# Semaphore numbering for the MoE expert loop: initial credits on gu_read, sgT_sb and y_sb, with the zeroing of the MoE buffers split per buffer

A Trainium2 kernel in raw Bass, reviewed for correctness before it was run.

## The reference

~~~python
import math
import jax, jax.numpy as jnp
from jax import lax
import numpy as np
D_MODEL = 1024
BATCH = 1
SEQ = 256
DEPTH = 1
HEAD_DIM = 64
N_HEADS_MIX = D_MODEL // HEAD_DIM
N_FOX = N_HEADS_MIX // 2
N_MOBA = N_HEADS_MIX - N_FOX
FOX_W = N_FOX * HEAD_DIM
MOBA_W = N_MOBA * HEAD_DIM
IN_COLS = 3 * FOX_W + N_FOX + 3 * MOBA_W
FOX_Q_BLOCK = 128
MOBA_BLOCK = 256
MOBA_TOPK = 3
MOBA_Q_CHUNK = 16
N_BUCKETS = 32
MAX_DISTANCE = 128
N_MEM = 256
N_CROSS_HEADS = 4
CROSS_HEAD_DIM = D_MODEL // N_CROSS_HEADS
N_EXPERTS = 32
TOP_K = 4
D_EXPERT = D_MODEL
SWIGLU_LIMIT = 7.0
SWIGLU_ALPHA = 1.702
EXPERT_BLOCK = 128
DEEPNORM_ALPHA = (2 * DEPTH) ** 0.25
DEEPNORM_BETA = (8 * DEPTH) ** -0.25
LN_EPS = 1e-5
kernel_name = "fox_moba_hymba_deepnorm_moe"
def layer_norm(x, g, b):
    x32 = x.astype(jnp.float32)
    mu = jnp.mean(x32, axis=-1, keepdims=True)
    var = jnp.mean(jnp.square(x32 - mu), axis=-1, keepdims=True)
    y = (x32 - mu) * lax.rsqrt(var + LN_EPS)
    return (y * g.astype(jnp.float32) + b.astype(jnp.float32)).astype(x.dtype)
def split_heads(t, n_heads, head_dim):
    B, S, _ = t.shape
    return t.reshape(B, S, n_heads, head_dim).transpose(0, 2, 1, 3)
def merge_heads(t):
    B, H, S, d = t.shape
    return t.transpose(0, 2, 1, 3).reshape(B, S, H * d)
def t5_bucket(dist):
    max_exact = N_BUCKETS // 2
    n = jnp.maximum(dist, 0)
    nf = jnp.maximum(n, 1).astype(jnp.float32)
    large = max_exact + (jnp.log(nf / max_exact) / math.log(MAX_DISTANCE / max_exact)
                         * (N_BUCKETS - max_exact)).astype(jnp.int32)
    large = jnp.minimum(large, N_BUCKETS - 1)
    return jnp.where(n < max_exact, n, large)
def fox_attention(q, k, v, log_f):
    B, H, S, d = q.shape
    c = jnp.cumsum(log_f, axis=-1)
    scale = d ** -0.5
    kpos = jnp.arange(S)
    def block(i):
        start = i * FOX_Q_BLOCK
        qb = lax.dynamic_slice_in_dim(q, start, FOX_Q_BLOCK, axis=2)
        cb = lax.dynamic_slice_in_dim(c, start, FOX_Q_BLOCK, axis=2)
        qpos = start + jnp.arange(FOX_Q_BLOCK)
        logits = jnp.einsum('bhqd,bhkd->bhqk', qb, k,
                            preferred_element_type=jnp.float32) * scale
        logits = logits + cb[..., :, None] - c[..., None, :]
        logits = jnp.where(kpos[None, :] <= qpos[:, None], logits, -jnp.inf)
        p = jax.nn.softmax(logits, axis=-1)
        return jnp.einsum('bhqk,bhkd->bhqd', p.astype(v.dtype), v)
    out = lax.map(block, jnp.arange(S // FOX_Q_BLOCK))
    return jnp.moveaxis(out, 0, 2).reshape(B, H, S, d)
def moba_attention(q, k, v, rel_bias):
    B, H, S, d = q.shape
    nblk = -(-S // MOBA_BLOCK)
    pad = nblk * MOBA_BLOCK - S
    kp = jnp.pad(k, ((0, 0), (0, 0), (0, pad), (0, 0)))
    vp = jnp.pad(v, ((0, 0), (0, 0), (0, pad), (0, 0)))
    kb = kp.reshape(B, H, nblk, MOBA_BLOCK, d)
    vb = vp.reshape(B, H, nblk, MOBA_BLOCK, d)
    kmean = jnp.mean(kb.astype(jnp.float32), axis=3)
    n_sel = min(MOBA_TOPK, nblk)
    scale = d ** -0.5
    bias_tab = rel_bias.T.astype(jnp.float32)
    bidx = jnp.arange(B)[:, None, None, None]
    hidx = jnp.arange(H)[None, :, None, None]
    hidx5 = jnp.arange(H)[None, :, None, None, None]
    offs = jnp.arange(MOBA_BLOCK)
    def chunk(ci):
        start = ci * MOBA_Q_CHUNK
        qc = lax.dynamic_slice_in_dim(q, start, MOBA_Q_CHUNK, axis=2)
        qpos = start + jnp.arange(MOBA_Q_CHUNK)
        own = start // MOBA_BLOCK
        gate = jnp.einsum('bhcd,bhnd->bhcn', qc.astype(jnp.float32), kmean)
        gate = jnp.where(jnp.arange(nblk) < own, gate, -jnp.inf)
        gval, sel = lax.top_k(gate, n_sel)
        sel_ok = gval > -jnp.inf
        ks = kb[bidx, hidx, sel]
        vs = vb[bidx, hidx, sel]
        lg_sel = jnp.einsum('bhcd,bhcnkd->bhcnk', qc, ks,
                            preferred_element_type=jnp.float32) * scale
        dist_sel = qpos[None, None, :, None, None] - (sel[..., None] * MOBA_BLOCK + offs)
        lg_sel = lg_sel + bias_tab[hidx5, t5_bucket(dist_sel)]
        lg_sel = jnp.where(sel_ok[..., None], lg_sel, -jnp.inf)
        k_own = lax.dynamic_slice_in_dim(kp, own * MOBA_BLOCK, MOBA_BLOCK, axis=2)
        v_own = lax.dynamic_slice_in_dim(vp, own * MOBA_BLOCK, MOBA_BLOCK, axis=2)
        lg_own = jnp.einsum('bhcd,bhkd->bhck', qc, k_own,
                            preferred_element_type=jnp.float32) * scale
        dist_own = qpos[:, None] - (own * MOBA_BLOCK + offs)[None, :]
        lg_own = lg_own + bias_tab[:, t5_bucket(dist_own)][None]
        lg_own = jnp.where(dist_own >= 0, lg_own, -jnp.inf)
        logits = jnp.concatenate(
            [lg_sel.reshape(B, H, MOBA_Q_CHUNK, n_sel * MOBA_BLOCK), lg_own], axis=-1)
        p = jax.nn.softmax(logits, axis=-1).astype(v.dtype)
        p_sel = p[..., :n_sel * MOBA_BLOCK].reshape(B, H, MOBA_Q_CHUNK, n_sel, MOBA_BLOCK)
        p_own = p[..., n_sel * MOBA_BLOCK:]
        return (jnp.einsum('bhcnk,bhcnkd->bhcd', p_sel, vs)
                + jnp.einsum('bhck,bhkd->bhcd', p_own, v_own))
    out = lax.map(chunk, jnp.arange(S // MOBA_Q_CHUNK))
    return jnp.moveaxis(out, 0, 2).reshape(B, H, S, d)
def hybrid_mixer(x, w_in, b_forget, w_out, rel_bias):
    proj = jnp.einsum('bsd,de->bse', x, w_in)
    cuts = [FOX_W, 2 * FOX_W, 3 * FOX_W, 3 * FOX_W + N_FOX,
            3 * FOX_W + N_FOX + MOBA_W, 3 * FOX_W + N_FOX + 2 * MOBA_W]
    q_f, k_f, v_f, f_logit, q_m, k_m, v_m = jnp.split(proj, cuts, axis=-1)
    log_f = jax.nn.log_sigmoid((f_logit + b_forget).astype(jnp.float32))
    log_f = log_f.transpose(0, 2, 1)
    o_f = fox_attention(split_heads(q_f, N_FOX, HEAD_DIM), split_heads(k_f, N_FOX, HEAD_DIM),
                        split_heads(v_f, N_FOX, HEAD_DIM), log_f)
    o_m = moba_attention(split_heads(q_m, N_MOBA, HEAD_DIM), split_heads(k_m, N_MOBA, HEAD_DIM),
                         split_heads(v_m, N_MOBA, HEAD_DIM), rel_bias)
    o = merge_heads(jnp.concatenate([o_f, o_m.astype(o_f.dtype)], axis=1))
    return jnp.einsum('bse,ed->bsd', o, w_out)
def memory_cross_attention(x, mem, w_q, w_k, w_v, w_o):
    q = split_heads(jnp.einsum('bsd,de->bse', x, w_q), N_CROSS_HEADS, CROSS_HEAD_DIM)
    k = split_heads(jnp.einsum('bmd,de->bme', mem, w_k), N_CROSS_HEADS, CROSS_HEAD_DIM)
    v = split_heads(jnp.einsum('bmd,de->bme', mem, w_v), N_CROSS_HEADS, CROSS_HEAD_DIM)
    logits = jnp.einsum('bhsd,bhmd->bhsm', q, k,
                        preferred_element_type=jnp.float32) * CROSS_HEAD_DIM ** -0.5
    p = jax.nn.softmax(logits, axis=-1).astype(v.dtype)
    o = merge_heads(jnp.einsum('bhsm,bhmd->bhsd', p, v))
    return jnp.einsum('bse,ed->bsd', o, w_o)
def moe_ffn(x, w_router, b_router, w_gate_up, b_gate_up, w_down, b_down):
    B, S, D = x.shape
    T = B * S
    TK = T * TOP_K
    xt = x.reshape(T, D)
    logits = (xt @ w_router + b_router).astype(jnp.float32)
    top_val, top_idx = lax.top_k(logits, TOP_K)
    gates = jax.nn.softmax(top_val, axis=-1)
    e_flat = top_idx.reshape(-1)
    order = jnp.argsort(e_flat)
    e_sorted = e_flat[order]
    counts = jnp.zeros((N_EXPERTS,), jnp.int32).at[e_flat].add(1)
    padded = ((counts + EXPERT_BLOCK - 1) // EXPERT_BLOCK) * EXPERT_BLOCK
    start = jnp.cumsum(counts) - counts
    pend = jnp.cumsum(padded)
    pstart = pend - padded
    rank = jnp.arange(TK, dtype=jnp.int32) - start[e_sorted]
    dest = jnp.zeros((TK,), jnp.int32).at[order].set(pstart[e_sorted] + rank)
    n_blocks = -(-TK // EXPERT_BLOCK) + N_EXPERTS
    n_pad = n_blocks * EXPERT_BLOCK
    slot_token = jnp.full((n_pad,), T, jnp.int32).at[dest].set(
        jnp.arange(TK, dtype=jnp.int32) // TOP_K)
    x_pad = jnp.concatenate([xt, jnp.zeros((1, D), xt.dtype)], axis=0)
    xs = x_pad[slot_token].reshape(n_blocks, EXPERT_BLOCK, D)
    block_expert = jnp.minimum(
        jnp.searchsorted(pend, jnp.arange(n_blocks, dtype=jnp.int32) * EXPERT_BLOCK, side='right'),
        N_EXPERTS - 1)
    def expert_block(args):
        xb, e = args
        h = xb @ w_gate_up[e] + b_gate_up[e]
        g, u = h[:, :D_EXPERT], h[:, D_EXPERT:]
        g = jnp.minimum(g, SWIGLU_LIMIT)
        u = jnp.clip(u, -SWIGLU_LIMIT, SWIGLU_LIMIT)
        glu = g * jax.nn.sigmoid(g * SWIGLU_ALPHA)
        return ((u + 1.0) * glu) @ w_down[e] + b_down[e]
    ys = lax.map(expert_block, (xs, block_expert)).reshape(n_pad, D)
    y = jnp.einsum('tkd,tk->td', ys[dest].reshape(T, TOP_K, D), gates.astype(ys.dtype))
    return y.reshape(B, S, D)
def setup_inputs(seed: int = 0) -> dict:
    key = jax.random.key(seed)
    ks = jax.random.split(key, 24)
    D, L, F, E = D_MODEL, DEPTH, D_EXPERT, N_EXPERTS
    beta = DEEPNORM_BETA
    def nrm(k, shape, scale):
        return jax.random.normal(k, shape, jnp.float32) * scale
    col_scale = jnp.concatenate([
        jnp.ones((2 * FOX_W,), jnp.float32), jnp.full((FOX_W,), beta, jnp.float32),
        jnp.ones((N_FOX + 2 * MOBA_W,), jnp.float32), jnp.full((MOBA_W,), beta, jnp.float32)])
    return {
        "x": nrm(ks[0], (BATCH, SEQ, D), 1.0),
        "mem": nrm(ks[1], (BATCH, N_MEM, D), 1.0),
        "w_in": nrm(ks[2], (L, D, IN_COLS), D ** -0.5) * col_scale,
        "b_forget": 3.0 + nrm(ks[3], (L, N_FOX), 1.0),
        "w_mix_out": nrm(ks[4], (L, D, D), beta * D ** -0.5),
        "rel_bias": nrm(ks[5], (N_BUCKETS, N_MOBA), 0.5),
        "ln1_g": 1.0 + nrm(ks[6], (L, D), 0.02),
        "ln1_b": nrm(ks[7], (L, D), 0.02),
        "w_cq": nrm(ks[8], (L, D, D), D ** -0.5),
        "w_ck": nrm(ks[9], (L, D, D), D ** -0.5),
        "w_cv": nrm(ks[10], (L, D, D), beta * D ** -0.5),
        "w_co": nrm(ks[11], (L, D, D), beta * D ** -0.5),
        "ln2_g": 1.0 + nrm(ks[12], (L, D), 0.02),
        "ln2_b": nrm(ks[13], (L, D), 0.02),
        "w_router": nrm(ks[14], (L, D, E), D ** -0.5),
        "b_router": nrm(ks[15], (L, E), 0.01),
        "w_gate_up": nrm(ks[16], (L, E, D, 2 * F), beta * D ** -0.5),
        "b_gate_up": nrm(ks[17], (L, E, 2 * F), 0.01),
        "w_down": nrm(ks[18], (L, E, F, D), beta * F ** -0.5),
        "b_down": nrm(ks[19], (L, E, D), 0.01),
        "ln3_g": 1.0 + nrm(ks[20], (L, D), 0.02),
        "ln3_b": nrm(ks[21], (L, D), 0.02),
    }
def reference(x, mem, w_in, b_forget, w_mix_out, rel_bias, ln1_g, ln1_b,
              w_cq, w_ck, w_cv, w_co, ln2_g, ln2_b,
              w_router, b_router, w_gate_up, b_gate_up, w_down, b_down,
              ln3_g, ln3_b):
    for l in range(DEPTH):
        h = hybrid_mixer(x, w_in[l], b_forget[l], w_mix_out[l], rel_bias)
        x = layer_norm(DEEPNORM_ALPHA * x + h, ln1_g[l], ln1_b[l])
        h = memory_cross_attention(x, mem, w_cq[l], w_ck[l], w_cv[l], w_co[l])
        x = layer_norm(DEEPNORM_ALPHA * x + h, ln2_g[l], ln2_b[l])
        h = moe_ffn(x, w_router[l], b_router[l], w_gate_up[l], b_gate_up[l],
                    w_down[l], b_down[l])
        x = layer_norm(DEEPNORM_ALPHA * x + h, ln3_g[l], ln3_b[l])
    return x
_drawn_inputs = setup_inputs
def setup_inputs(seed=0):
    import zlib
    import numpy as np
    out = dict(_drawn_inputs(seed))
    spreads = {}
    factors = {'rel_bias': 2.713,
     'b_router': 20.811,
     'b_gate_up': 26.391,
     'b_down': 8.0,
     'ln3_g': 8.725,
     'ln3_b': 8.12}
    for name, (base, spread) in spreads.items():
        noise = np.random.default_rng([zlib.crc32(name.encode()), seed]).standard_normal(out[name].shape)
        drawn = base * np.exp(spread * noise) if base else spread * noise
        out[name] = __import__('jax').numpy.asarray(drawn.astype(out[name].dtype))
    for name, factor in factors.items():
        out[name] = (out[name] * factor).astype(out[name].dtype)
    return out
~~~

## The kernel before

This version passed the check below.

Parts that the change does not touch are left out, as marked.

~~~python
import math
from contextlib import ExitStack
import numpy as np
import concourse.bass as bass
from concourse import mybir
P = 128
D = 1024
T = 256
TT = T // P
KD = D // P
HD = 64
NFOX = 8
NMOBA = 8
NH = NFOX + NMOBA
FW = NFOX * HD
NMEM = 256
NCH = 4
CHD = D // NCH
NE = 32
F = D
TOPK = 4
LIMIT = 7.0
SW_ALPHA = 1.702
ALPHA = 2.0 ** 0.25
EPS = 1e-5
NEG = -1e30
HALF = 512
CAP = 64
NBUCKETS, MAXDIST = 32, 128
XB = T // CAP - 1
NQ = NE * XB
MAXX = (T * TOPK) // CAP
NSTEP = NE + MAXX + 2
C_ID = 0
C_AID = C_ID + P
C_TRI = C_AID + P
C_ONE = C_TRI + P
C_STR = C_ONE + P
C_SEL = C_STR + P
C_MASK = C_SEL + P
# ... lines 41 to 43 left out
C_EID = C_IO32 + NE
C_BLK = C_EID + 1
C_EPS = C_BLK + 1
NCONST = C_EPS + 1
GROUPS = ["qf", "kf", "vf", "qm", "km", "vm", "ck0", "ck1", "cv0", "cv1",
          "wo0", "wo1", "cq0", "cq1", "co0", "co1"]
GSLOTS = 6
CH = 12
GUC = 8
# ... lines 53 to 111 left out
def hybrid_layer(nc, x, mem, w_in, b_forget, w_mix_out, rel_bias, ln1_g, ln1_b, w_cq, w_ck, w_cv, w_co,
# ... lines 113 to 115 left out
    ALU = mybir.AluOpType
    ACT = mybir.ActivationFunctionType
    AX = mybir.AxisListType.X
    JOB = prefix_jobs()
    NJOB = len(JOB)
    ctx = ExitStack()
    with ctx:
        ctx.enter_context(nc.allow_non_contiguous_dma("rows of weights, skewed and broadcast rows"))
        def sb(name, shape, dt=f32):
            return ctx.enter_context(nc.sbuf_tensor(name, shape, dt))
        def sem(name):
            return ctx.enter_context(nc.semaphore(name))
        ring = sb("ring", [P, CH, 2048])
        K = sb("K", [P, NCONST])
# ... lines 130 to 136 left out
        kcT = sb("kcT", [P, KD, NMEM])
        vc = sb("vc", [P, 2, D])
        L = sb("L", [P, 4, 512])
        PT = sb("PT", [P, 2, 512])
# ... lines 141 to 160 left out
        M = sb("M", [P, TT, NE])
        E = sb("E", [P, TT, NE])
        gsum = sb("gsum", [P, TT, 2])
        RK = sb("RK", [P, TT, NSTEP])
        GT = sb("GT", [P, TT, NSTEP])
        SEL = sb("SEL", [P, NSTEP])
# ... lines 167 to 175 left out
        S = after[:, 896:1152].rearrange("p (t c) -> p t c", t=TT)
        Sg = after[:, 1152:1408].rearrange("p (t c) -> p t c", t=TT)
        SgT = after[:, 1408:1664]
        bsel = after[:, 1664:1792].rearrange("p (i c) -> p i c", i=2)
        fz = PT[0:NFOX, :, :].rearrange("p a b -> p (a b)").rearrange("p (i t) -> p i t", i=4)
# ... lines 181 to 189 left out
        bgu = kcT[:, :, :].rearrange("p k m -> p (k m)")
        bdn = vc[:, 0, :]
        ysb = vc[:, 1, :]
        Xg = reg_k[:, 0:1024]
        gbuf = reg_k[:, 1024:1536]
# ... lines 195 to 200 left out
        bank = [ctx.enter_context(nc.psum_tensor(f"bank{b}", [P, HALF], f32)) for b in range(8)]
        gate_ps, up_ps, xy_ps, tr_ps = bank[0], bank[1], bank[2], bank[3]
        acc = [[bank[4], bank[5]], [bank[6], bank[7]]]
        t5_dram = nc.dram_tensor("t5_rows", (NMOBA, 3 * P), f32).ap()
# ... lines 205 to 243 left out
        tables_ready = sem("tables_ready")
        moe_zeroed = sem("moe_zeroed")
        chunk_in = [sem(f"chunk_in{c}") for c in range(CH)]
        chunks_used = sem("chunks_used")
# ... lines 248 to 253 left out
        xgTa_sb, xgTb_sb = sem("xgTa_sb"), sem("xgTb_sb")
        gu_done, gu_read = sem("gu_done"), sem("gu_read")
        g_ready, sig_ready, gs_ready, h_ready = sem("g_ready"), sem("sig_ready"), sem("gs_ready"), sem("h_ready")
        hT_done, hT_sb = sem("hT_done"), sem("hT_sb")
        y_done, y_sb = sem("y_done"), sem("y_sb")
        sgT_done, sgT_sb = sem("sgT_done"), sem("sgT_sb")
        scattered = sem("scattered")
        stored = sem("stored")
# ... lines 262 to 283 left out
        FOX_BASE = {"qf": 0, "kf": FW, "vf": 2 * FW}
        MOBA_BASE = 3 * FW + NFOX
        MOBA = {"qm": MOBA_BASE, "km": MOBA_BASE + FW, "vm": MOBA_BASE + 2 * FW}
# ... lines 287 to 296 left out
                w = w_gate_up[0][bass.ds(e, 1), c * P:(c + 1) * P, :]
                return w.rearrange("o p n -> (o p) n")
            w = w_down[0][bass.ds(e, 1), (c - GUC) * 2 * P:(c - GUC + 1) * 2 * P, :]
            return w.rearrange("o (j p) n -> p (o j) n", p=P)
        def chunk_tile(c):
            return ring[:, c, :] if c < GUC else ring[:, c, :].rearrange("p (j n) -> p j n", j=2)
        block = ctx.enter_context(nc.Block())
        @block.sync
        def _(sp):
            for n, g in enumerate(GROUPS):
                if n >= GSLOTS:
                    wait_filled(sp, (GROUPS[n - GSLOTS], 1))
                sp.dma_start(group_tile(g), group_source(g)).then_inc(group_in[n % GSLOTS], 16)
            def load_chunk(e, c):
                sp.dma_start(chunk_tile(c), chunk_source(e, c)).then_inc(chunk_in[c], 16)
            for n in range(len(GROUPS) - GSLOTS, len(GROUPS)):
                wait_filled(sp, (GROUPS[n], 1))
                for c in (2 * (n % GSLOTS), 2 * (n % GSLOTS) + 1):
                    load_chunk(0, c)
            def wait_used(c, n):
                if c == GUC - 1:
                    sp.wait_ge(gu_done, n)
                elif c == CH - 1:
                    sp.wait_ge(y_done, n)
                else:
                    counted = c + 1 if c < GUC else c
                    sp.wait_ge(chunks_used, n * (CH - 2) + (counted - (CH - 2)))
            with sp.Fori(1, NE) as n:
                for c in range(CH):
                    wait_used(c, n)
                    load_chunk(n, c)
            sp.wait_ge(tables_ready, 1)
            pairs = sp.value_load(ctl[0:1, MAXX:MAXX + 1], min_val=0, max_val=MAXX // 2)
            with sp.If(pairs > 0):
                with sp.Fori(0, pairs * 2) as m:
                    e = sp.value_load(ctl[0:1, bass.ds(m, 1)], min_val=0, max_val=NE - 1)
                    for c in range(CH):
                        wait_used(c, m + NE)
                        load_chunk(e, c)
            for tt in range(TT):
                sp.wait_ge(ln_out, 2 * TT + tt + 1)
                sp.dma_start(out[0, tt * P:(tt + 1) * P, :], x_nat[:, tt, :]).then_inc(stored, 16)
            sp.wait_ge(stored, 16 * TT)
        @block.gpsimd
        def _(pool):
            nc.gpsimd.memset(c8[:, :], 0.0)
            nc.gpsimd.memset(RK[:, :, :], 0.0)
            nc.gpsimd.memset(GT[:, :, :], 0.0)
            nc.gpsimd.memset(SEL[:, :], 0.0).then_inc(zeroed, 1)
            def normalise(h, wid):
                pool.wait_ge(rsum_ready, h + 1)
                for tt, (a, b) in enumerate(wid):
                    last = nc.gpsimd.tensor_scalar(L[:, h % 4, a:b], L[:, h % 4, a:b],
                                                   rsums[:, h, tt:tt + 1], None, ALU.mult)
                last.then_inc(probs_ready, 1)
            def ln_bias(i, dst):
                pool.wait_ge(ln_in[i], 32)
                for tt in range(TT):
                    pool.wait_ge(gained, TT * i + tt + 1)
                    nc.gpsimd.tensor_tensor(dst[:, tt, :], dst[:, tt, :], lnb[:, :], ALU.add).then_inc(ln_out, 1)
            for h in range(NH):
                normalise(h, [(0, P), (P, 3 * P)])
            ln_bias(0, x1)
            for h in range(NH, NH + NCH):
                normalise(h, [(0, 256), (256, 512)])
            wait_filled(pool, ("co", NCH - 1))
            nc.gpsimd.memset(bgu, 0.0)
            nc.gpsimd.memset(SgT, 0.0)
            nc.gpsimd.memset(vc[:, :, :], 0.0).then_inc(moe_zeroed, 1)
            ln_bias(1, x2)
        @block.scalar
        def _(act):
            steps = [0]
            def chain(ins):
                steps[0] += 1
                ins.then_inc(act_step, 1)
                act.wait_ge(act_step, steps[0])
            act.dma_start(x_nat[:, :, :], x[0].rearrange("(t p) d -> p t d", p=P)).then_inc(x_in, 16)
            act.dma_start(K[:, :], consts).then_inc(const_in, 16)
            act.dma_start(mem_nat, mem[0].rearrange("(t p) d -> p t d", p=P)).then_inc(mem_in, 16)
            act.dma_start(wf[:, :, :], w_in[0][:, 3 * FW:3 * FW + NFOX].rearrange("(k p) n -> p k n", p=P)).then_inc(wf_in, 16)
            act.dma_start(bf[:, :], b_forget[0].rearrange("(h o) -> h o", o=1)).then_inc(wf_in, 16)
            act.wait_ge(rel_one, 1)
            act.dma_start(rel1[0:NBUCKETS, :], rel_bias).then_inc(rel_in, 16)
            for i, v in enumerate((ln1_g, ln1_b, ln2_g, ln2_b)):
                act.dma_start(lncol[:, i, :], v[0].rearrange("(k p) -> p k", p=P)).then_inc(lncol_in, 16)
            act.dma_start(wr[:, :, :], w_router[0].rearrange("(k p) n -> p k n", p=P)).then_inc(router_in, 16)
            act.dma_start(brow[:, :], b_router.to_broadcast([P, NE])).then_inc(router_in, 16)
            def load_ln(i, g, b):
                act.dma_start(lng[:, :], g.to_broadcast([P, D])).then_inc(ln_in[i], 16)
                act.dma_start(lnb[:, :], b.to_broadcast([P, D])).then_inc(ln_in[i], 16)
            def copy(name, dst, src=None, scale=1.0):
                wait_filled(act, name)
                evac(nc.scalar.activation(dst, B(name)[:, :] if src is None else src, ACT.Copy, scale=scale), name)
            def copy_q(name, i, scale):
                wait_filled(act, name)
                v = B(name)[:, :].rearrange("p (i t) -> p i t", i=2)
                nc.scalar.activation(qpad[0:64, i:i + 2, 0, :], v[0:64], ACT.Copy, scale=scale)
                evac(nc.scalar.activation(qpad[64:128, i:i + 2, 1, :], v[64:128], ACT.Copy, scale=scale), name)
            for j in (0, 2):
                copy(("xT", j), reg_b[:, 2 * j:2 * j + 2, :], B(("xT", j))[:, :].rearrange("p (a t) -> p a t", a=2))
            for j in (0, 2):
                copy(("mT", j), reg_c[:, 2 * j:2 * j + 2, :], B(("mT", j))[:, :].rearrange("p (a t) -> p a t", a=2))
            copy(("t5", 0), t5row[:, :], B(("t5", 0))[0:NMOBA, 0:3 * P])
            act.wait_ge(evacuated[JOB[("t5", 0)] % 8], JOB[("t5", 0)] // 8 + 1)
            act.dma_start(t5_dram, t5row[:, :]).then_inc(t5_stored, 16)
            act.wait_ge(t5_stored, 16)
            for j in range(4):
                wait_filled(act, ("mT", j))
            act.dma_start(t5t, bass.AP(t5_dram.tensor, t5_dram.offset, [[1, P], [3 * P, NMOBA], [1, 2 * P]])).then_inc(t5_in, 16)
            act.wait_ge(fz_ready, 1)
            chain(nc.scalar.activation(fz[:, 2, :], fz[:, 1, :], ACT.Exp, scale=-1.0))
            nc.scalar.activation(fz[:, 3, :], fz[:, 2, :], ACT.Ln, bias=1.0).then_inc(fl_ready, 1)
            copy_q(("qf", 0), 0, HD ** -0.5)
            copy_q(("qf", 1), 2, HD ** -0.5)
            copy(("vf", 0), reg_v[:, 0, 0:HALF])
            copy_q(("qm", 0), 4, HD ** -0.5)
            copy_q(("qm", 1), 6, HD ** -0.5)
            copy(("vm", 0), reg_v[:, 0, HALF:D])
            for g in range(2):
                for i in range(2):
                    copy((f"cv{g}", i), vc[:, i, g * HALF:(g + 1) * HALF])
            def exps(h, wid, src=None):
                act.wait_ge(logits_max, h + 1)
                for tt, (a, b) in enumerate(wid):
                    s = L[:, h % 4, a:b] if src is None else src[:, a:b]
                    last = nc.scalar.activation(L[:, h % 4, a:b], s, ACT.Exp, bias=negmax[:, h, tt:tt + 1],
                                                accum_out=psums[:, h, tt:tt + 1])
                return last
            for s in range(NH + 3):
                if s < NH:
                    exps(s, [(0, P), (P, 3 * P)]).then_inc(exp_done, 1)
                if 0 <= s - 2 < NH:
                    h = s - 2
                    if h >= 2:
                        if h % 2:
# ... lines 433 to 459 left out
            for s in range(NCH + 2):
# ... lines 461 to 469 left out
                if 0 <= s - 2 < NCH:
                    h = s - 2
                    copy(("co", h), reg_c[:, 2 * h:2 * h + 2, :], B(("co", h))[:, :].rearrange("p (a t) -> p a t", a=2))
            act.wait_ge(moe_zeroed, 1)
            act.dma_start(bgu[0:NE, :], b_gate_up[0]).then_inc(bgu_in, 16)
            act.dma_start(bdn[0:NE, :], b_down[0]).then_inc(bdn_in, 16)
            for tt in range(TT):
                std(1, tt)
# ... lines 478 to 497 left out
            def pair(p):
                for i in range(2):
                    act.wait_ge(g_ready, p * 2 + (i + 1))
                    nc.scalar.activation(sig, gbuf, ACT.Sigmoid, scale=SW_ALPHA).then_inc(sig_ready, 1)
                    if i == 0:
                        act.wait_ge(sgT_done, p + 1)
                        act.wait_ge(scattered, p + 1)
                        nc.scalar.activation(SgT[:, :], tr_ps[:, 0:T], ACT.Copy).then_inc(sgT_sb, 1)
                    else:
                        evac_xg(0, p + 2)
# ... lines 508 to 515 left out
            act.wait_ge(tables_ready, 1)
            extra = act.value_load(ctl[0:1, MAXX:MAXX + 1], min_val=0, max_val=MAXX // 2)
            with act.If(extra > 0):
                with act.Fori(NE // 2, extra + NE // 2) as p:
                    pair(p)
            for tt in range(TT):
                std(2, tt)
        @block.vector
        def _(dve):
# ... lines 525 to 684 left out
                                                      op0=ALU.mult, op1=ALU.mult, accum_out=gsum[:, tt, 0:1])
            chain(last)
            chain(nc.vector.reciprocal(gsum[:, :, 1], gsum[:, :, 0]))
            for tt in range(TT):
                nc.vector.tensor_scalar(GT[:, tt, 0:NE], E[:, tt, :], gsum[:, tt, 1:2], None, ALU.mult)
            name = ("rank", 0)
            wait_filled(dve, name)
            chain(nc.vector.tensor_copy(SEL[:, 0:NE], K[:, C_ID:C_ID + NE]))
            evac(nc.vector.tensor_tensor(RK[:, :, 0:NE], B(name)[:, 0:TT * NE].rearrange("p (a e) -> p a e", a=TT),
                                         M[:, :, :], ALU.mult), name)
            wait_evacuated(dve, name)
            for b in range(XB):
                nc.vector.tensor_copy(rep[:, 0, :, b * NE:(b + 1) * NE], RK[:, :, 0:NE])
                last = nc.vector.tensor_copy(rep[:, 1, :, b * NE:(b + 1) * NE], GT[:, :, 0:NE])
            last.then_inc(rep_ready, 1)
            for j in range(2):
                copy(("tabT", j), repT[:, j, :], B(("tabT", j))[0:NQ, 0:T])
            wait_evacuated(dve, ("tabT", 0))
            chain(nc.vector.tensor_reduce(out=cand[:, 0:1], in_=repT[:, 0, :], op=ALU.max, axis=AX))
            chain(nc.vector.tensor_scalar(repT[:, 0, :], repT[:, 0, :], K[0:NQ, C_BLK:C_BLK + 1], None, ALU.subtract))
            nc.vector.tensor_scalar(cand[:, 1:2], cand[:, 0:1], K[0:NQ, C_BLK:C_BLK + 1], None, ALU.is_gt).then_inc(cand_ready, 1)
            dve.wait_ge(cand_ready, 1)
            name = ("pos", 0)
            wait_filled(dve, name)
            evac(nc.vector.tensor_copy(cand[:, 2:3], B(name)[0:NQ, 0:1]), name)
            wait_evacuated(dve, name)
            nc.vector.tensor_scalar(Pq[:, :], K[0:NQ, C_IO32:C_IO32 + MAXX], cand[:, 2:3], cand[:, 1:2],
                                    ALU.is_equal, ALU.mult).then_inc(pq_ready, 1)
            name = ("over", 0)
            wait_filled(dve, name)
            ov = B(name)
            for tt in range(TT):
                nc.vector.tensor_copy(RK[:, tt, NE:NE + MAXX], ov[:, tt * MAXX:(tt + 1) * MAXX])
                nc.vector.tensor_copy(GT[:, tt, NE:NE + MAXX], ov[:, (2 + tt) * MAXX:(3 + tt) * MAXX])
            nc.vector.tensor_copy(SEL[:, NE:NE + MAXX], ov[:, 4 * MAXX:5 * MAXX])
            nc.vector.tensor_copy(ctl[:, 0:MAXX], ov[0:1, 5 * MAXX:6 * MAXX])
            nc.vector.tensor_scalar(ctl[:, MAXX:MAXX + 1], ov[0:1, 6 * MAXX:6 * MAXX + 1], 0.5, 0.25,
                                    ALU.mult, ALU.add).then_inc(tables_ready, 1)
            dve.wait_ge(tables_ready, 1)
            io64 = K[:, C_IO64:C_IO64 + CAP]
            def places(dst, p, gates):
                for i in range(2):
                    for tt in range(TT):
                        rk = RK[:, tt, bass.ds(p * 2 + i, 1)]
                        if gates:
                            last = nc.vector.tensor_scalar(dst[:, tt, i * CAP:(i + 1) * CAP], io64, rk,
                                                           GT[:, tt, bass.ds(p * 2 + i, 1)], ALU.is_equal, ALU.mult)
                        else:
                            last = nc.vector.tensor_scalar(dst[:, tt, i * CAP:(i + 1) * CAP], io64, rk, None, ALU.is_equal)
                return last
            def select(i, step):
                nc.vector.tensor_copy(bsel[:, i, :], SEL[:, bass.ds(step, 1)].to_broadcast([P, CAP])).then_inc(bsel_ready, 1)
            places(S, 0, False).then_inc(s_ready, 1)
            for i in range(2):
                select(i, i)
            places(Sg, 0, True).then_inc(sg_ready, 1)
            def pair(p):
                for i in range(2):
                    n1 = p * 2 + (i + 1)
                    dve.wait_ge(gu_done, n1)
                    nc.vector.tensor_scalar(gbuf, gate_ps[:, :], LIMIT, None, ALU.min).then_inc(g_ready, 1)
                    nc.vector.tensor_scalar(ubuf, up_ps[:, :], LIMIT, -LIMIT, ALU.min, ALU.max).then_inc(gu_read, 1)
                    select(i, p * 2 + (i + 2))
                    dve.wait_ge(sig_ready, n1)
                    dve.wait_ge(g_ready, n1)
                    nc.vector.tensor_tensor(gs, gbuf, sig, ALU.mult).then_inc(gs_ready, 1)
                    dve.wait_ge(gs_ready, n1)
                    dve.wait_ge(gu_read, n1)
                    nc.vector.scalar_tensor_tensor(out=hbuf, in0=ubuf, scalar=1.0, in1=gs,
                                                   op0=ALU.add, op1=ALU.mult).then_inc(h_ready, 1)
                    if i == 0:
                        places(S, p + 1, False).then_inc(s_ready, 1)
                    else:
                        places(Sg, p + 1, True).then_inc(sg_ready, 1)
                    dve.wait_ge(y_done, n1)
                    rows = slice(i * CAP, (i + 1) * CAP)
                    nc.vector.tensor_copy(ysb[rows, 0:HALF], xy_ps[0:CAP, :])
                    nc.vector.tensor_copy(ysb[rows, HALF:D], xy_ps[CAP:P, :]).then_inc(y_sb, 1)
            with dve.Fori(0, NE // 2) as p:
                pair(p)
            extra = dve.value_load(ctl[0:1, MAXX:MAXX + 1], min_val=0, max_val=MAXX // 2)
            with dve.If(extra > 0):
                with dve.Fori(NE // 2, extra + NE // 2) as p:
                    pair(p)
            dve.wait_ge(scattered, extra + (NE // 2 + 1))
            for tt in range(TT):
                for half in range(2):
                    last = nc.vector.bn_stats(stats[:, 2, tt, half, :], acc[tt][half][:, :])
                chain(last)
                nc.vector.bn_aggr(mv[:, 2, tt, :], stats[:, 2, tt, :, :].rearrange("p a b -> p (a b)")).then_inc(var_ready, 1)
            dve.wait_ge(ln_in[2], 32)
            for tt in range(TT):
                dve.wait_ge(std_ready, TT * 2 + tt + 1)
                chain(nc.vector.reciprocal(rstd[:, 2, tt, 1:2], rstd[:, 2, tt, 0:1]))
                for half in range(2):
                    last = nc.vector.tensor_scalar(x_nat[:, tt, half * HALF:(half + 1) * HALF], acc[tt][half][:, :],
                                                   mv[:, 2, tt, 0:1], rstd[:, 2, tt, 1:2], ALU.subtract, ALU.mult)
                chain(last)
                chain(nc.vector.tensor_tensor(x_nat[:, tt, :], x_nat[:, tt, :], lng[:, :], ALU.mult))
                nc.vector.tensor_tensor(x_nat[:, tt, :], x_nat[:, tt, :], lnb[:, :], ALU.add).then_inc(ln_out, 1)
        @block.tensor
        def _(pe):
            mm = nc.tensor.matmul
            pe.wait_ge(const_in, 16)
            for src, tag, arrived in ((x_nat, "xT", x_in), (mem_nat, "mT", mem_in)):
                pe.wait_ge(arrived, 16)
                for j in range(4):
                    name = (tag, j)
                    wait_bank(pe, name)
                    for a in range(2):
                        for tt in range(TT):
                            k = 2 * j + a
                            last = nc.tensor.transpose(B(name)[:, a * T + tt * P:a * T + (tt + 1) * P],
                                                       src[:, tt, k * P:(k + 1) * P], ident)
                    fill(last, name)
            pe.wait_ge(rel_in, 16)
            wait_bank(pe, ("t5", 0))
            fill(mm(B(("t5", 0))[0:NMOBA, 0:3 * P], rel1[:, :], K[0:NBUCKETS + 1, C_T5:C_T5 + 3 * P],
                    start=True, stop=True), ("t5", 0))
            pe.wait_ge(wf_in, 32)
            name = ("f", 0)
            wait_bank(pe, name)
            for j in range(4):
                wait_evacuated(pe, ("xT", j))
            for k in range(KD):
                last = mm(B(name)[0:NFOX, 0:T], wf[:, k, :], reg_b[:, k, :], start=(k == 0), stop=(k == KD - 1))
            fill(last, name)
            def columns_out(g, src):
                w = group_tile(g)
                wait_group(pe, g)
                for j in range(2):
                    name = (g, j)
                    wait_bank(pe, name)
                    for a in range(2):
                        c = (2 * j + a) * P
# ... lines 820 to 916 left out
            for s in range(NCH + 2):
# ... lines 918 to 930 left out
                    for m in range(2):
                        for tt in range(TT):
                            last = nc.tensor.transpose(B(name)[:, m * T + tt * P:m * T + (tt + 1) * P],
                                                       L[:, h % 4, tt * NMEM + m * P:tt * NMEM + (m + 1) * P], ident)
                    fill(last, name)
                if 0 <= s - 2 < NCH:
                    h = s - 2
                    name = ("co", h)
                    wait_bank(pe, name)
                    wait_evacuated(pe, ("cpt", h))
                    for a in range(2):
                        for m in range(2):
                            last = mm(B(name)[:, a * T:(a + 1) * T], vc[:, m, h * CHD + a * P:h * CHD + (a + 1) * P],
                                      PT[:, h % 2, m * T:(m + 1) * T], start=(m == 0), stop=(m == 1))
                    fill(last, name)
            for h in range(NCH):
                wait_evacuated(pe, ("co", h))
            for tt in range(TT):
                for g in ("co0", "co1"):
                    tokens_out(g, reg_c, tt)
            transposes("x2T", x2, 1)
            pe.wait_ge(router_in, 32)
            name = ("router", 0)
            wait_bank(pe, name)
            for tt in range(TT):
                for k in range(KD):
                    last = mm(B(name)[:, tt * NE:(tt + 1) * NE], reg_b[:, k, tt * P:(tt + 1) * P], wr[:, k, :],
                              start=(k == 0), stop=(k == KD - 1))
            fill(last, name)
            tri, one = K[:, C_TRI:C_TRI + P], K[:, C_ONE:C_ONE + P]
            name = ("rank", 0)
            wait_bank(pe, name)
            pe.wait_ge(mask_ready, 1)
            mm(B(name)[:, 0:NE], tri, M[:, 0, :], start=True, stop=True)
            mm(B(name)[:, NE:2 * NE], one, M[:, 0, :], start=True, stop=False)
            fill(mm(B(name)[:, NE:2 * NE], tri, M[:, 1, :], start=False, stop=True), name)
            pe.wait_ge(rep_ready, 1)
            for j in range(2):
                name = ("tabT", j)
                wait_bank(pe, name)
                for tt in range(TT):
                    last = nc.tensor.transpose(B(name)[0:NQ, tt * P:(tt + 1) * P], rep[:, j, tt, :], ident)
                fill(last, name)
            name = ("pos", 0)
            wait_bank(pe, name)
            pe.wait_ge(cand_ready, 1)
            fill(mm(B(name)[0:NQ, 0:1], K[0:NQ, C_STR:C_STR + NQ], cand[:, 1:2], start=True, stop=True), name)
            name = ("over", 0)
            wait_bank(pe, name)
            pe.wait_ge(pq_ready, 1)
            wait_evacuated(pe, ("tabT", 1))
            ov = B(name)
            for j in range(2):
                for tt in range(TT):
                    c = (2 * j + tt) * MAXX
                    mm(ov[:, c:c + MAXX], repT[:, j, tt * P:(tt + 1) * P], Pq[:, :], start=True, stop=True)
            mm(ov[:, 4 * MAXX:5 * MAXX], K[0:NQ, C_SEL:C_SEL + P], Pq[:, :], start=True, stop=True)
            mm(ov[0:1, 5 * MAXX:6 * MAXX], K[0:NQ, C_EID:C_EID + 1], Pq[:, :], start=True, stop=True)
            fill(mm(ov[0:1, 6 * MAXX:6 * MAXX + 1], K[0:NQ, C_ONE:C_ONE + 1], cand[:, 1:2], start=True, stop=True), name)
            pe.wait_ge(moe_zeroed, 1)
            pe.wait_ge(bgu_in, 16)
            for b in range(8):
                last_job = max(n for n in JOB.values() if n % 8 == b)
                if last_job == JOB[("over", 0)]:
                    pe.wait_ge(tables_ready, 1)
                else:
                    pe.wait_ge(evacuated[b], last_job // 8 + 1)
            def gather(m):
                pe.wait_ge(s_ready, m)
                for half in range(2):
                    dst = (xy_ps, tr_ps)[half]
                    for tt in range(TT):
                        last = mm(dst[:, :], S[:, tt, :], x2[:, tt, half * HALF:(half + 1) * HALF],
                                  start=(tt == 0), stop=(tt == TT - 1))
                    last.then_inc((xg0_done, xg1_done)[half], 1)
            def transpose_xg(half, m):
                pe.wait_ge((xg0_sb, xg1_sb)[half], m)
                for j in range(4):
                    k = 4 * half + j
                    last = nc.tensor.transpose((xy_ps, tr_ps)[half][:, j * P:(j + 1) * P], Xg[:, k * P:(k + 1) * P], ident)
                last.then_inc((xgTa_done, xgTb_done)[half], 1)
            pe.wait_ge(ln_out, 2 * TT)
            gather(1)
            for tt in range(TT):
                for half in range(2):
                    mm(acc[tt][half][:, :], K[:, C_AID:C_AID + P], x2[:, tt, half * HALF:(half + 1) * HALF],
                       start=True, stop=False, skip_group_check=True)
            for half in range(2):
                transpose_xg(half, 1)
            pe.wait_ge(bdn_in, 16)
            for tt in range(TT):
                for half in range(2):
                    mm(acc[tt][half][:, :], repT[:, 1, tt * P:(tt + 1) * P], bdn[0:NQ, half * HALF:(half + 1) * HALF],
                       start=False, stop=False, skip_group_check=True)
            def scatter():
                for tt in range(TT):
                    for half in range(2):
                        last = mm(acc[tt][half][:, :], SgT[:, tt * P:(tt + 1) * P], ysb[:, half * HALF:(half + 1) * HALF],
                                  start=False, stop=False, skip_group_check=True)
                last.then_inc(scattered, 1)
            def gate_up(p, i):
                n = p * 2 + i
                pe.wait_ge(gu_read, n)
                pe.wait_ge(bsel_ready, n + 1)
                for ps, c0 in ((gate_ps, 0), (up_ps, F)):
                    for half in range(2):
                        c = c0 + half * HALF
                        mm(ps[half * CAP:(half + 1) * CAP, :], bsel[:, i, :], bgu[:, c:c + HALF], start=True, stop=False)
                if i == 0:
                    pe.wait_ge(xgTa_sb, p + 1)
                for k in range(KD):
                    if i == 0 and k == KD // 2:
                        pe.wait_ge(xgTb_sb, p + 1)
                    pe.wait_ge(chunk_in[k], n * 16 + 16)
                    for ps, c0 in ((gate_ps, 0), (up_ps, F)):
                        for half in range(2):
                            c = c0 + half * HALF
                            last = mm(ps[half * CAP:(half + 1) * CAP, :], xgT[:, k, i * CAP:(i + 1) * CAP],
                                      ring[:, k, c:c + HALF], start=False, stop=(k == KD - 1))
                    if k < KD - 1:
                        last.then_inc(chunks_used, 1)
                last.then_inc(gu_done, 1)
            def transpose_h(n1):
                pe.wait_ge(h_ready, n1)
                for j in range(4):
                    last = nc.tensor.transpose(tr_ps[:, j * P:(j + 1) * P], hbuf[:, j * P:(j + 1) * P], ident)
                last.then_inc(hT_done, 1)
            def down(p, n, ks):
                for k in ks:
                    c, j = GUC + k // 2, k % 2
                    if j == 0:
                        pe.wait_ge(chunk_in[c], n * 16 + 16)
                    w = chunk_tile(c)
                    a = (k % 4) * P + (k // 4) * CAP
                    for half in range(2):
                        last = mm(xy_ps[half * CAP:(half + 1) * CAP, :], hT[:, a:a + CAP],
                                  w[:, j, half * HALF:(half + 1) * HALF], start=(k == 0), stop=(k == KD - 1))
                    if j and k < KD - 1:
                        last.then_inc(chunks_used, 1)
                if k == KD - 1:
                    last.then_inc(y_done, 1)
            def pair(p):
                gate_up(p, 0)
                pe.wait_ge(y_sb, p * 2)
                pe.wait_ge(sgT_sb, p)
                scatter()
                pe.wait_ge(sg_ready, p + 1)
                pe.wait_ge(xgTb_sb, p + 1)
                for tt in range(TT):
                    last = nc.tensor.transpose(tr_ps[:, tt * P:(tt + 1) * P], Sg[:, tt, :], ident)
                last.then_inc(sgT_done, 1)
                pe.wait_ge(sgT_sb, p + 1)
                transpose_h(p * 2 + 1)
                pe.wait_ge(hT_sb, p * 2 + 1)
                down(p, p * 2, range(KD))
                gate_up(p, 1)
                pe.wait_ge(y_sb, p * 2 + 1)
                gather(p + 2)
                pe.wait_ge(xg1_sb, p + 2)
                transpose_h(p * 2 + 2)
                transpose_xg(0, p + 2)
                pe.wait_ge(hT_sb, p * 2 + 2)
                pe.wait_ge(xgTa_sb, p + 2)
                down(p, p * 2 + 1, range(KD // 2))
                transpose_xg(1, p + 2)
                down(p, p * 2 + 1, range(KD // 2, KD))
            with pe.Fori(0, NE // 2) as p:
                pair(p)
            pe.wait_ge(tables_ready, 1)
            extra = pe.value_load(ctl[0:1, MAXX:MAXX + 1], min_val=0, max_val=MAXX // 2)
            with pe.If(extra > 0):
                with pe.Fori(NE // 2, extra + NE // 2) as p:
                    pair(p)
            pe.wait_ge(y_sb, extra * 2 + NE)
            pe.wait_ge(sgT_sb, extra + NE // 2)
            scatter()
INS = ["x", "mem", "w_in", "b_forget", "w_mix_out", "rel_bias", "ln1_g", "ln1_b", "w_cq", "w_ck", "w_cv", "w_co",
       "ln2_g", "ln2_b", "w_router", "b_router", "w_gate_up", "b_gate_up", "w_down", "b_down", "ln3_g", "ln3_b"]
def kernel(**inputs):
    import concourse.bacc as bacc
    from concourse.bass_utils import run_bass_kernel_spmd
    nc = bacc.Bacc("TRN2", target_bir_lowering=False, num_devices=1)
    arrays = {f"in_{n}": np.ascontiguousarray(inputs[n]) for n in INS}
    arrays["in_consts"] = constants()
    args = [nc.dram_tensor(n, a.shape, mybir.dt.from_np(a.dtype), kind="ExternalInput").ap() for n, a in arrays.items()]
    out = nc.dram_tensor("out", (1, T, D), mybir.dt.float32, kind="ExternalOutput").ap()
    hybrid_layer(nc, *args, out)
    r = run_bass_kernel_spmd(nc, [arrays], core_ids=[0])
    return r.results[0]["out"]
~~~

## The change

Every buffer that the expert loop on the tensor engine waits for gets a real first increment, so the first trip no longer waits for zero. The pool engine announces the zeroed `SgT` on `sgT_sb` and the zeroed `ysb` on `y_sb`. The tensor engine gives the first credit of `gu_read` itself once all PSUM banks are drained. `moe_zeroed` then covers only `bgu` and `bdn`, so the bias loads can start earlier, and every later wait on the three semaphores moves up by one.

~~~diff
--- before.py
+++ after.py
@@ -360,10 +360,11 @@
             for h in range(NH, NH + NCH):
                 normalise(h, [(0, 256), (256, 512)])
             wait_filled(pool, ("co", NCH - 1))
             nc.gpsimd.memset(bgu, 0.0)
-            nc.gpsimd.memset(SgT, 0.0)
-            nc.gpsimd.memset(vc[:, :, :], 0.0).then_inc(moe_zeroed, 1)
+            nc.gpsimd.memset(bdn, 0.0).then_inc(moe_zeroed, 1)
+            nc.gpsimd.memset(SgT, 0.0).then_inc(sgT_sb, 1)
+            nc.gpsimd.memset(ysb, 0.0).then_inc(y_sb, 1)
             ln_bias(1, x2)
         @block.scalar
         def _(act):
             steps = [0]
@@ -748,9 +749,9 @@
                     dve.wait_ge(sig_ready, n1)
                     dve.wait_ge(g_ready, n1)
                     nc.vector.tensor_tensor(gs, gbuf, sig, ALU.mult).then_inc(gs_ready, 1)
                     dve.wait_ge(gs_ready, n1)
-                    dve.wait_ge(gu_read, n1)
+                    dve.wait_ge(gu_read, p * 2 + (i + 2))
                     nc.vector.scalar_tensor_tensor(out=hbuf, in0=ubuf, scalar=1.0, in1=gs,
                                                    op0=ALU.add, op1=ALU.mult).then_inc(h_ready, 1)
                     if i == 0:
                         places(S, p + 1, False).then_inc(s_ready, 1)
@@ -994,8 +995,9 @@
                 if last_job == JOB[("over", 0)]:
                     pe.wait_ge(tables_ready, 1)
                 else:
                     pe.wait_ge(evacuated[b], last_job // 8 + 1)
+            pe.sem_inc(gu_read, 1)
             def gather(m):
                 pe.wait_ge(s_ready, m)
                 for half in range(2):
                     dst = (xy_ps, tr_ps)[half]
@@ -1029,9 +1031,9 @@
                                   start=False, stop=False, skip_group_check=True)
                 last.then_inc(scattered, 1)
             def gate_up(p, i):
                 n = p * 2 + i
-                pe.wait_ge(gu_read, n)
+                pe.wait_ge(gu_read, n + 1)
                 pe.wait_ge(bsel_ready, n + 1)
                 for ps, c0 in ((gate_ps, 0), (up_ps, F)):
                     for half in range(2):
                         c = c0 + half * HALF
@@ -1070,22 +1072,22 @@
                 if k == KD - 1:
                     last.then_inc(y_done, 1)
             def pair(p):
                 gate_up(p, 0)
-                pe.wait_ge(y_sb, p * 2)
-                pe.wait_ge(sgT_sb, p)
+                pe.wait_ge(y_sb, p * 2 + 1)
+                pe.wait_ge(sgT_sb, p + 1)
                 scatter()
                 pe.wait_ge(sg_ready, p + 1)
                 pe.wait_ge(xgTb_sb, p + 1)
                 for tt in range(TT):
                     last = nc.tensor.transpose(tr_ps[:, tt * P:(tt + 1) * P], Sg[:, tt, :], ident)
                 last.then_inc(sgT_done, 1)
-                pe.wait_ge(sgT_sb, p + 1)
+                pe.wait_ge(sgT_sb, p + 2)
                 transpose_h(p * 2 + 1)
                 pe.wait_ge(hT_sb, p * 2 + 1)
                 down(p, p * 2, range(KD))
                 gate_up(p, 1)
-                pe.wait_ge(y_sb, p * 2 + 1)
+                pe.wait_ge(y_sb, p * 2 + 2)
                 gather(p + 2)
                 pe.wait_ge(xg1_sb, p + 2)
                 transpose_h(p * 2 + 2)
                 transpose_xg(0, p + 2)
@@ -1100,10 +1102,10 @@
             extra = pe.value_load(ctl[0:1, MAXX:MAXX + 1], min_val=0, max_val=MAXX // 2)
             with pe.If(extra > 0):
                 with pe.Fori(NE // 2, extra + NE // 2) as p:
                     pair(p)
-            pe.wait_ge(y_sb, extra * 2 + NE)
-            pe.wait_ge(sgT_sb, extra + NE // 2)
+            pe.wait_ge(y_sb, extra * 2 + (NE + 1))
+            pe.wait_ge(sgT_sb, extra + (NE // 2 + 1))
             scatter()
 INS = ["x", "mem", "w_in", "b_forget", "w_mix_out", "rel_bias", "ln1_g", "ln1_b", "w_cq", "w_ck", "w_cv", "w_co",
        "ln2_g", "ln2_b", "w_router", "b_router", "w_gate_up", "b_gate_up", "w_down", "b_down", "ln3_g", "ln3_b"]
 def kernel(**inputs):
~~~

## The check

The check is the build for the chip, then a run in the instruction-level simulator with its race detector on. The run must end, and the outputs must be finite and agree with the reference within bounds. The ways it can end:

A. it passes
B. a data race: two accesses to the same memory (SBUF, PSUM or DRAM) that nothing orders, a PSUM bank conflict among them
C. a semaphore race: a wait that different increments can meet, or an increment or clear that is not ordered with a wait and can change what the wait sees
D. deadlock or hang: instructions wait on each other for ever, whether the build finds the cycle, the simulator stops, or the run times out
E. NaN or inf turns up in an output or on the way
F. wrong values: finite, but they differ from the reference by more than the check allows
G. a read of memory that was never written or still holds another tile's data, or an access out of bounds
H. the build refuses the kernel: no space, an operand or instruction that the hardware rules do not allow, or a check of the builder such as low-precision accumulation
I. the chip stops the program with an error

## The review, before the run

The risk is in the counts, in the order between the new incrementers and the old ones, and in what `moe_zeroed` no longer covers.

**gu_read.** PE adds 1 with `pe.sem_inc(gu_read, 1)`. DVE adds 1 per expert step after reading `up_ps`. `gate_up` waits for `n + 1`:
- n=0 needs 1, which is PE's own credit.
- n=1 needs 2, the credit plus the first DVE read.

DVE waits for `p * 2 + (i + 2)`. At p=0, i=0 that is 2. At p=15, i=1 it is 33, and 1+32 increments exist by then. Without this shift DVE could have read `ubuf` before its own write had landed, but the shift is there.

PE's credit precedes every DVE increment: credit, PE wait, matmuls, `gu_done`, `dve.wait_ge(gu_done, n1)`, DVE increment. No wait can be met by the wrong increment. The credit is a sequencer increment and does not by itself prove that earlier matmuls are complete. Nothing relies on that, because the loop over the eight banks already waits for `evacuated` or `tables_ready`.

**sgT_sb.** Pool adds 1 with the memset of `SgT`, and ACT adds 1 per pair.
- At p=0, PE waits for 1 before `scatter()` and for 2 before `transpose_h`.
- ACT's first write waits for `scattered >= 1`, which follows PE's wait for Pool's increment. So the memset is ordered before ACT's overwrite, although ACT's `moe_zeroed` wait no longer covers it.
- At p=1 the waits are 2 and 3.
- The last wait is `extra + 17`, against 1 + 16 + extra increments.

**y_sb.** Pool adds 1 with the memset of `ysb`, and DVE adds 1 per step.
- Pair p waits for 2p+1 before its scatter and 2p+2 before `gather(p + 2)`. The second is Pool's increment plus 2p+1 DVE steps, exactly the step whose `xy_ps` is about to be overwritten.
- DVE's first write to `ysb` waits for `y_done >= 1`. PE raises that in program order after the first scatter, so after Pool's memset.
- The final wait is `extra * 2 + 33`, against 1 + 32 + 2·extra.

**moe_zeroed.** It fires after the memsets of `bgu` and `bdn`, which Pool runs in order. ACT's loads into `bgu[0:NE, :]` and `bdn[0:NE, :]` still wait for it. So does PE, which also needs the zeros in rows 32..95 of `bdn` and 32..127 of `bgu`. `vc[:, 0, :]` and `vc[:, 1, :]` are `bdn` and `ysb`, so the two memsets together still cover all of `vc`. All four memsets stay behind `wait_filled(pool, ("co", NCH - 1))`, so the earlier PE readers of `vc` are finished.

**Second cover for the first scatter.** PE waits `pe.wait_ge(ln_out, 2 * TT)` before `gather(1)`. Pool raises the last `ln_out` in `ln_bias(1, x2)`, after these memsets. The zeroed buffers are thus ordered ahead of their readers twice.

**Deadlock.** Pool's two new increments wait for nothing new. PE's credit comes well before the first `gate_up`. ACT's first wait on `scattered` still needs only the first scatter, whose waits on `y_sb` and `sgT_sb` Pool alone meets. The optional loop for extra pairs uses the same formulas.

**Other waits.** The weight stream uses `gu_done`, `y_done`, `chunks_used` and `chunk_in`, none of which were renumbered. The visible ACT code only increments `sgT_sb`. A hidden wait on a renumbered semaphore in the omitted ACT lines would be one too weak, but the visible protocol gives ACT no need for one.

**Build.** The register expressions have shapes already used in the same loops. Memset on a two-dimensional view is already done for `bgu`. Shapes, dtypes, PSUM use and arithmetic are unchanged, and the first scatter still adds zeros.

The least trusted place is `pe.sem_inc(gu_read, 1)`. It is the only standalone increment in the visible code, and it makes PE a second source for a semaphore that DVE otherwise owns. Its order is closed by `gu_done`. What remains is whether the builder accepts the call.

Chances: A 0.87, B 0.02, C 0.04, D 0.02, E 0.005, F 0.01, G 0.005, H 0.025, I 0.005.
Forecast: A.

## The result

The version passed the check.

## Which parts matter

Each of these was run through the same check:

- the change without its part at lines 364 to 365 (from `nc.gpsimd.memset(SgT, 0.0)`) of the kernel before: deadlocked ("DeadlockException: Deadlock detected! / simulate(): machine quiescent with 9 timeline(s) still parked — deadlock: /   core 0 I-1211: parked on SemWait { wait: SyncWait { sync_type: semaphore, id: 194, ant_name: Some("y_done"), wait_mode: sem_ge_reg, wait_value: None, wait_reg: Some("DVE_tmp_1162") }, receive_overhead_ns: 7 }")
- the change without its part at lines 1074 to 1075 (from `pe.wait_ge(y_sb, p * 2)`) of the kernel before: failed with a data race ("RaceCondition: Single-core race (core 0) / READ(vc) without proper synchronization with prior op WRITE(vc) which is DVE instruction #234, but this READ is only synchronized with DVE instructions through #229. / Prior Instruction I-1243 : DVE TensorCopy wait:S[y_done]>=R[DVE_tmp_1169] out=[dt.float32@vc_set+132096:[[2048, 64], [1, 512]]] in=[dt.float32@bank2_set:[[512, 64], [1, 512]]] ")
- the change without its part at lines 1087 to 1105 (from `pe.wait_ge(y_sb, p * 2 + 1)`) of the kernel before: failed with a data race ("PsumBankConflict: PSUM bank conflict (core 0): PE WRITE(bank2) and the earlier DVE READ(bank2) both use PSUM bank 2, partitions 0-31, and nothing orders them: the earlier instruction is DVE instruction #223 and engine PE is only synchronized with DVE instructions through #222. Two engines may not access one 2048-byte PSUM bank within the same 32-partition quadrant at the same time, reads included and whether or not their bytes overlap (here partitions 0-63 on DVE and 0-127 on PE): the bank is one single-ported RAM per partition and the hardware does not ")

## Why

The change puts one real increment in front of three counters and raises every later wait by one. It holds because each credit can arrive before the first wait, no other increment can meet that wait, and every renumbered wait still counts the same use as before.

**The credits on `y_sb` and `sgT_sb`.** In code order, the first trip on PE has `pe.wait_ge(y_sb, p * 2 + 1)`, then `scatter()`, then `down`, which raises `y_done`. DVE has `dve.wait_ge(y_done, n1)` before the copies that raise `y_sb`. The first wait for 1 can therefore be met only by Pool's `nc.gpsimd.memset(ysb, 0.0).then_inc(y_sb, 1)`. `sgT_sb` works the same way, because ACT's copy into `SgT` waits for `scattered`.

The run with the old memsets shows this for `y_sb`. It lacks the `sgT_sb` credit as well, but PE comes to the `y_sb` wait first: PE waits for `y_sb` at 1, DVE stands at `y_done`, and neither moves. The tool names DVE's `y_done` wait; PE's place is read from the code.

**The wait before `scatter()`.** Pair p needs both halves of `ysb` from pair p-1, which is Pool's 1 plus 2p steps of DVE. With the old `p * 2` the last step is not counted. The run without that part failed with `READ(vc)` against a DVE write at `vc_set+132096`. With 2048 elements per partition that is partition 64, offset 1024: `ysb[64:128, 0:HALF]`, the copy of i = 1.

The companion wait on `sgT_sb` is redundant from p = 1 on, because pair p-1 has already waited for `p + 2` with its own p, the same number. At p = 0, `pe.wait_ge(ln_out, 2 * TT)` already lies behind Pool's memsets.

**The wait before `gather(p + 2)`.** `gather` writes `xy_ps`, which is bank 2. DVE's two copies for step i = 0 must have read it, so the count is Pool's 1 plus 2p + 1, that is `p * 2 + 2`. One less gave the PSUM conflict on bank 2, between a PE write and a DVE read of partitions 0-63. `s_ready` does not help there: `places(S, p + 1, False)` stands before DVE's `y_done` wait.

That same part also held the two final waits. The run stopped at bank 2, so it does not test them alone. By count they need 1 + 32 + 2·extra and 1 + 16 + extra, as written.

**The wait before `transpose_h`.** The new `pe.wait_ge(sgT_sb, p + 2)` counts this pair's ACT copy out of `tr_ps`. With `p + 1`, PE could write bank 3 while ACT still reads it; `h_ready` does not cover this, since ACT raises `sig_ready` before that copy. Not run.

**`gu_read`.** `pe.sem_inc(gu_read, 1)` precedes the first `gate_up` on the same engine, and DVE's first increment needs `gu_done`. Without the credit the first `gate_up` would wait for ever (not run). From the second step on, PE has already passed `pe.wait_ge(h_ready, n1)` in `transpose_h`, and DVE produces `hbuf` only after reading both PSUM tiles. The exact numbers of PE's `gu_read` waits therefore carry little load. No run shows the `gu_read` edits separately.

**`moe_zeroed`.** Pool zeroes `bgu` and then `bdn` before raising it, and ACT's bias loads and PE wait for it. PE reads `bdn[0:NQ]` with NQ = 96, and the load fills 32 rows, so the zeros in rows 32 to 95 are needed and present.

The evidence does not show whether the bias loads really start earlier, nor what the change does to run time.

## On a chip

The pass leaves open how a standalone increment from PE behaves next to DVE's increments on the same semaphore in hardware; no run on a chip is shown. The Trainium skill's page on PSUM warns that an increment on a sequencer instruction does not prove earlier engine work complete. By the code nothing needs that here, since the waits on `evacuated` and `tables_ready` stand before `pe.sem_inc(gu_read, 1)`.

## The review in hindsight

The forecast was right. The deciding step was the count for `y_sb`: "The second is Pool's increment plus 2p+1 DVE steps, exactly the step whose `xy_ps` is about to be overwritten." The bank 2 conflict in the run with the old number confirms it. The argument that DVE's first `y_sb` follows the first scatter also names the cycle on which the run without the credits stopped.

One claim is stronger than the code supports: "Without this shift DVE could have read `ubuf` before its own write had landed". The line just before is `dve.wait_ge(gs_ready, n1)`, and `gs_ready` is raised by a DVE instruction later than the write of `ubuf`, which probably orders the read as well; not run.

Least trust went to `pe.sem_inc(gu_read, 1)` and its acceptance by the builder, which the pass settles. The review did not notice that `h_ready` already covers PE's later `gu_read` waits. The runs show the load on `y_sb`.

## What to carry to other kernels

When a semaphore gets an initial credit, list every wait on it and raise all of them together. Here the run without Pool's two credits deadlocked, and the two runs with a `y_sb` wait left behind ended in an SBUF race and in a PSUM bank conflict.
For the first wait, check that the credit's source needs nothing that lies behind that wait, and that every other increment does lie behind it.
For each later wait, name the last use it must cover and count the increments up to it, credit included.
